# A change to a kernel

A Trainium2 kernel in Tile for eight cores. Each change is traced through the code before it is run; then its result is given, and at the end why.

## The inputs

From the reference program:

~~~python
D_MODEL = 1024
BATCH = 1
SEQ = 512
DEPTH = 1
CHUNK = 64
MIX_WIDTH = D_MODEL
CONV_W = MIX_WIDTH // 2
LRU_W = MIX_WIDTH - CONV_W
N_CONV_HEADS = 8
N_LRU_HEADS = 8
CONV_HD = CONV_W // N_CONV_HEADS
LRU_HD = LRU_W // N_LRU_HEADS
SHORT_CONV_K = 3
LRU_CONV_K = 4
LRU_C = 8.0
N_IN = 3 * CONV_W + 2 * LRU_W
PEER_HEADS = 8
PEER_TOPK = 16
N_KEYS = 128
N_EXPERTS = N_KEYS * N_KEYS
PEER_DK = 128
PEER_DK_HALF = PEER_DK // 2
PEER_BLOCK = 128
EPS = 1e-6
kernel_name = "hybrid_conv_rglru_peer_adaln_block"
_drawn_inputs = setup_float32
def setup_float32(seed: int = 0) -> dict:
    key = jax.random.key(0)
    ks = jax.random.split(key, 24)
    f32 = jnp.float32
    L = DEPTH
    def nrm(k, shape, scale):
        return jax.random.normal(k, shape, f32) * scale
    a8 = jax.random.uniform(ks[13], (L, N_LRU_HEADS, LRU_HD), f32, 0.9, 0.999)
    a_base = a8 ** (1.0 / LRU_C)
    lru_lambda = jnp.log(a_base) - jnp.log1p(-a_base)
    return {
        "x": nrm(ks[0], (BATCH, SEQ, D_MODEL), 1.0),
        "c": nrm(ks[1], (BATCH, D_MODEL), 1.0),
        "w_ada": nrm(ks[2], (L, D_MODEL, 6 * D_MODEL), 0.5 * D_MODEL ** -0.5),
        "b_ada": nrm(ks[3], (L, 6 * D_MODEL), 0.02),
        "norm1_g": 1.0 + nrm(ks[4], (L, D_MODEL), 0.02),
        "w_in": nrm(ks[5], (L, D_MODEL, N_IN), D_MODEL ** -0.5),
        "conv_a_w": nrm(ks[6], (L, SHORT_CONV_K, CONV_W), SHORT_CONV_K ** -0.5),
        "conv_b_w": nrm(ks[7], (L, LRU_CONV_K, LRU_W), LRU_CONV_K ** -0.5),
        "conv_b_b": nrm(ks[8], (L, LRU_W), 0.02),
        "w_r": nrm(ks[9], (L, N_LRU_HEADS, LRU_HD, LRU_HD), LRU_HD ** -0.5),
        "b_r": nrm(ks[10], (L, N_LRU_HEADS, LRU_HD), 0.02),
        "w_i": nrm(ks[11], (L, N_LRU_HEADS, LRU_HD, LRU_HD), LRU_HD ** -0.5),
        "b_i": nrm(ks[12], (L, N_LRU_HEADS, LRU_HD), 0.02),
        "lru_lambda": lru_lambda,
        "gn_a": 1.0 + nrm(ks[14], (L, CONV_W), 0.02),
        "gn_b": 1.0 + nrm(ks[15], (L, LRU_W), 0.02),
        "w_out": nrm(ks[16], (L, MIX_WIDTH, D_MODEL), MIX_WIDTH ** -0.5),
        "norm2_g": 1.0 + nrm(ks[17], (L, D_MODEL), 0.02),
        "w_q": nrm(ks[18], (L, D_MODEL, PEER_HEADS * PEER_DK), D_MODEL ** -0.5),
        "sub_keys": nrm(ks[19], (L, PEER_HEADS, 2, N_KEYS, PEER_DK_HALF), PEER_DK_HALF ** -0.5),
        "expert_u": nrm(ks[20], (L, N_EXPERTS, D_MODEL), D_MODEL ** -0.5),
        "expert_v": nrm(ks[21], (L, N_EXPERTS, D_MODEL), PEER_HEADS ** -0.5),
        "final_g": 1.0 + nrm(ks[22], (D_MODEL,), 0.02),
    }
def setup_float32(seed=0):
    import zlib
    import numpy as np
    out = dict(_drawn_inputs(seed))
    spreads = {}
    factors = {'norm1_g': 5.495,
     'conv_b_b': 3.281,
     'b_r': 53.912,
     'b_i': 48.931,
     'gn_a': 22.112,
     'gn_b': 53.321,
     'norm2_g': 29.417,
     'final_g': 22.299}
    for name, (base, spread) in spreads.items():
        noise = np.random.default_rng([zlib.crc32(name.encode()), seed]).standard_normal(out[name].shape)
        drawn = base * np.exp(spread * noise) if base else spread * noise
        out[name] = __import__('jax').numpy.asarray(drawn.astype(out[name].dtype))
    for name, factor in factors.items():
        out[name] = (out[name] * factor).astype(out[name].dtype)
    return out
def setup_inputs():
    return {k: jnp.asarray(v).astype(jnp.bfloat16) for k, v in setup_float32(0).items()}
~~~

## The kernel

This version passes the check below. Parts that the changes do not touch are left out, as marked.

~~~python
from concourse import mybir
import concourse.bass as bass
from concourse.masks import make_identity
ALL = ("core_a", "core_b", "hbm")
GROUPS = [list(range(8))]
BF = mybir.dt.bfloat16
HF = mybir.dt.float16
F32 = mybir.dt.float32
I32 = mybir.dt.int32
ACT = mybir.ActivationFunctionType
OP = mybir.AluOpType
AX = mybir.AxisListType
EPS = 1e-6
NEG = -3.0e38
def input_shard_spec():
    return {
        "w_ada": (None, None, ALL),
        "b_ada": (None, ALL),
        "conv_a_w": (None, None, ALL),
        "conv_b_w": (None, None, ALL),
        "conv_b_b": (None, ALL),
        "w_r": (None, ALL, None, None),
# ... lines 23 to 29 left out
def kernel(tc, ins, outs):
    nc = tc.nc
    V, S, T, G = nc.vector, nc.scalar, nc.tensor, nc.gpsimd
    def coll(dst, src, stream=None, **kw):
        with tc.collective(replica_groups=GROUPS, shared_outs=[dst], sems=1, stream=stream) as cc:
            (r,) = cc.sems
            inc = cc.remote_dma_broadcast_einops(dst, src, remote_sem=r, **kw)
            cc.wait_inc(r, inc, acquire=[dst])
    pid = nc.sync.partition_id()
    with tc.sbuf_pool(name="const", bufs=1) as cp, \
# ... lines 40 to 42 left out
        def pa(shape, dt):
            return pp.tile(shape, dt, tag="a", bufs=2, name="psa")
        def pb(shape, dt):
            return pp.tile(shape, dt, tag="b", bufs=2, name="psb")
        def pc(shape, dt):
            return pp.tile(shape, dt, tag="c", bufs=4, name="psc")
        def pu2(shape, dt):
            return pp.tile(shape, dt, tag="u", bufs=2, name="psu")
        idf = cp.tile([128, 128], F32, name="idf")
        make_identity(nc, idf[:])
        with tc.sbuf_pool(name="front", bufs=1) as fp:
            crow = fp.tile([9, 128], BF, name="crow")
# ... lines 55 to 57 left out
            rowsA = fp.tile([32, 128], BF, name="rowsA")
            V.memset(rowsA[:], 0.0)
            rowsB = fp.tile([16, 128], BF, name="rowsB")
            wri = fp.tile([128, 2, 64], BF, name="wri")
            cbr = fp.tile([128, 64], BF, name="cbr")
            fgrow = cp.tile([8, 128], BF, name="fgrow")
# ... lines 64 to 80 left out
            def depend(late, early):
                tc.add_manual_dep(late.ins, early.ins.name,
                                  mybir.DependencyInfo(mybir.DependencyClass.Sync, mybir.DependencyReason.DATA), reason="throttle")
            def bulk(out, in_, window=5):
                d = nc.sync.dma_start(out=out, in_=in_)
                for gd in gates_on:
                    depend(d, gd)
                if len(queue) >= window:
                    tc.add_manual_dep(d.ins, queue[-window].ins.name,
                                      mybir.DependencyInfo(mybir.DependencyClass.Sync, mybir.DependencyReason.DATA), reason="throttle")
                queue.append(d)
                return d
            xt = fp.tile([128, 4, 1024], BF, name="xt")
            def loadx(lo):
                for tt in lo:
                    bulk(xt[:, tt, :], ins["x"][0, tt * 128:(tt + 1) * 128, :])
            wada = wp.tile([128, 8, 768], BF, tag="w16", bufs=2, name="wada")
            for k in range(8):
                bulk(wada[:, k, :], ins["w_ada"][0, k * 128:(k + 1) * 128, :])
            win = fp.tile([128, 8, 5, 64], BF, name="win")
            secs = (1, 3, 2, 4, 0)
            def loadw(slot):
                bulk(win[:, :, slot, :], ins["w_in"][0, :, bass.ds(pid * 64 + secs[slot] * 512, 64)].rearrange("(k p) c -> p k c", p=128))
# ... lines 104 to 106 left out
            def uvtile(nm):
                return wp.tile([128, 1024], BF, tag="uv", bufs=16, name=nm)
            us = []
            xown = fp.tile([128, 2, 256], BF, name="xown")
            def loadu(n, win_=5):
                for i in range(len(us), n):
                    u = uvtile("u")
                    bulk(u[:], ins["expert_u"][0, i * 128:(i + 1) * 128, :], win_)
                    us.append(u)
            keys = fp.tile([128, 4, 2, 2, 64], BF, name="keys")
            wq = wp.tile([128, 8, 1024], BF, tag="w16", bufs=2, name="wq")
            def loadug(lo, hi, gate):
                for i in range(lo, hi):
                    u = uvtile("u")
                    depend(bulk(u[:], ins["expert_u"][0, i * 128:(i + 1) * 128, :], 3), gate)
                    us.append(u)
            def loadwq(lo, hi, gate):
                for k in range(lo, hi):
                    d = bulk(wq[:, k, :], ins["w_q"][0, k * 128:(k + 1) * 128, :], 3)
                    depend(d, gate)
            idh = cp.tile([128, 128], HF, name="idh")
            idb = cp.tile([128, 128], BF, name="idb")
            epst = cp.tile([128, 1], F32, name="epst")
            V.memset(epst[:], EPS)
            dum = cp.tile([128, 1], F32, name="dum")
            def preload(fn):
                S.activation(dum[:], epst[:], fn)
            preload(ACT.Tanh)
            ones = cp.tile([128, 256], BF, name="ones")
            V.memset(ones[:], 1.0)
            qpad = cp.tile([128, 8, 2, 64], HF, name="qpad")
            V.memset(qpad[:], 0.0)
            cin = fp.tile([128, 515], HF, name="cin")
            L = slice(64, 128)
            C = slice(0, 64)
            V.memset(cin[L, 0:3], 0.0)
            cina = fp.tile([128, 514], HF, name="cina")
# ... lines 144 to 146 left out
            id2 = cp.tile([128, 64], BF, name="id2")
            id4 = cp.tile([128, 32], F32, name="id4")
            pair = cp.tile([128, 4, 32], F32, name="pair")
# ... lines 150 to 153 left out
            def warm(n, tag="u"):
                pw = (pc if tag == "c" else pu2)([128, 256], F32)
                for _ in range(2 * n):
                    T.matmul(pw[:], ones[:, 0:128], ones[:], start=True, stop=True)
# ... lines 158 to 160 left out
            ch = fp.tile([128, 8], F32, name="ch")
            V.tensor_scalar(ch[:], cT[:, 0:8], 0.5, None, OP.mult)
            cth = fp.tile([128, 8], F32, name="cth")
            S.activation(cth[:], cT[:, 0:8], ACT.Tanh, scale=0.5)
            lam = fp.tile([128, 1], F32, name="lam")[L, :]
            V.tensor_copy(lam, cT[L, 8:9])
            sm = fp.tile([128, 10], F32, name="sm")
            V.tensor_scalar(sm[L, 0:1], lam, -1.0, None, OP.mult)
            V.tensor_tensor(sm[L, 1:2], sm[L, 0:1], lam, OP.max)
            cact = fp.tile([128, 8], HF, name="cact")
# ... lines 171 to 175 left out
            mhalf = cp.tile([128, 1], F32, name="mhalf")
# ... lines 177 to 179 left out
            par = cp.tile([128, 32], F32, name="par")
# ... lines 181 to 189 left out
            cbh = fp.tile([128, 1], BF, name="cbh")
# ... lines 191 to 194 left out
            hb = fp.tile([128, 2], F32, name="hb")
            V.tensor_tensor(hb[L, :], hbp[L, :], par[L, 15:17], OP.add)
            V.tensor_scalar(hb[L, :], hb[L, :], 0.5, None, OP.mult)
            wg = fp.tile([128, 4, 2, 64], HF, name="wg")
            dg = fp.tile([128, 4, 64], HF, name="dg")
            da = fp.tile([128, 3, 64], HF, name="da")
            for t in range(4):
                V.tensor_scalar(wg[L, t, :, :], wri[L, :, :], par[L, 17 + t:18 + t], None, OP.mult)
            ss = fp.tile([128, 4], F32, name="ss")
            xn = xt[:].bitcast(HF)
            rs = fp.tile([128, 4], F32, name="rs")
            xnT = fp.tile([128, 8, 512], HF, name="xnT")
            def xsq(tt, eng):
                junk = fp.tile([128, 1024], BF, tag="junk", bufs=2, name="junk")
                if eng is S:
                    S.activation(junk[:], xt[:, tt, :], ACT.Square, accum_out=ss[:, tt:tt + 1])
                else:
                    V.scalar_tensor_tensor(junk[:], xt[:, tt, :], 1.0, xt[:, tt, :], OP.mult, OP.mult, accum_out=ss[:, tt:tt + 1])
            def xscale(tt, r):
                V.tensor_scalar(xn[:, tt, :], xt[:, tt, :], r, None, OP.mult)
            def xtr(tt):
                pt = pc([128, 8, 128], HF)
                for dt in range(8):
                    T.transpose(pt[:, dt, :], xn[:, tt, dt * 128:(dt + 1) * 128], idh[:])
                return pt
            def xev(tt, pt, eng):
                if eng is S:
                    S.activation(xnT[:, :, tt * 128:(tt + 1) * 128], pt[:], ACT.Copy)
                else:
                    V.tensor_copy(xnT[:, :, tt * 128:(tt + 1) * 128], pt[:])
# ... lines 225 to 229 left out
            adaown = fp.tile([128, 6], F32, name="adaown")
            gada = V.tensor_tensor(adaown[:], ps[:], par[:, 0:6], OP.add)
            ada = cp.tile([128, 8, 6], F32, name="ada")
# ... lines 233 to 235 left out
            par2 = cp.tile([128, 16], F32, name="par2")
# ... lines 237 to 252 left out
            wout = wp.tile([128, 8, 1024], BF, tag="w16", bufs=2, name="wout")
# ... lines 254 to 268 left out
            UT = wp.tile([128, 8, 2048], BF, name="UT")
            ucount = [0]
            pend = []
            def ut(tag=None):
                i = ucount[0]
                ucount[0] += 1
                pt = (pc if tag == "c" else pu2)([128, 8, 128], BF)
                for dt in range(8):
                    T.transpose(pt[:, dt, :], us[i][:, dt * 128:(dt + 1) * 128], idb[:])
                pend.append((i, pt))
            def uc(eng):
                i, pt = pend.pop(0)
                if eng is S:
                    S.activation(UT[:, :, i * 128:(i + 1) * 128], pt[:], ACT.Copy)
                else:
                    V.tensor_copy(UT[:, :, i * 128:(i + 1) * 128], pt[:])
            rlast = [None]
            def rsqrt(nm, src, scale, n):
                w = fp.tile([128, 2, n], F32, tag="rw" + nm, bufs=1, name="rw" + nm)
                V.tensor_scalar(w[:, 0, :], src, scale, EPS, OP.mult, OP.add)
                rlast[0] = G.tensor_tensor(w[:, 1, :], w[:, 0, :], mhalf[:].to_broadcast([128, n]), OP.pow)
                return w[:, 1, :]
            act = wp.tile([128, 16, 8, 4, 16], BF, name="act")
            umm = []
            ust = {}
            def uone(h, i):
                n = i % 2
                if n == 0:
                    ust[0] = pc([128, 2, 256], F32)
                pu = ust[0]
                while ucount[0] < min(16, i + 3):
                    ut()
                    uc(S)
                for dt in range(8):
                    mm = T.matmul(pu[:, n, :], UT[:, dt, i * 128:(i + 1) * 128], H[:, h, :, dt, :], start=(dt == 0), stop=(dt == 7))
                umm.append(mm)
                if n == 1:
                    S.activation(act[:, i - 1:i + 1, :, 2 * h:2 * h + 2, :].rearrange("p i r t q -> p i r (t q)"),
                                 pu[:].rearrange("p i (r t) -> p i r t", r=8), ACT.Gelu)
            def uphase(h, lo, hi):
                for i in range(2 * lo, 2 * hi):
                    uone(h, i)
            A1 = cp.tile([128, 8], F32, name="A1")
            V.scalar_tensor_tensor(A1[:], sc1, 1.0, par[:, 6:14], OP.add, OP.mult)
            sh1h = cp.tile([128, 8], HF, name="sh1h")
            wins = fp.tile([128, 8, 5, 64], HF, name="wins")
            V.tensor_copy(sh1h[:], sh1)
            A2 = cp.tile([128, 8], F32, name="A2")
            V.scalar_tensor_tensor(A2[:], sc2, 1.0, par2[:, 0:8], OP.add, OP.mult)
            def wscale(lo):
                for k in range(8):
                    if lo and k in (1, 4, 7):
                        S.activation(wins[:, k, lo:lo + 2, :], win[:, k, lo:lo + 2, :], ACT.Copy, scale=A1[:, k:k + 1])
                    else:
                        V.tensor_scalar(wins[:, k, lo:lo + 2, :], win[:, k, lo:lo + 2, :], A1[:, k:k + 1], None, OP.mult)
            zbp = pa([128, 4], F32)
            def zbias(c, m, w):
                for k in range(8):
                    T.matmul(zbp[0:m, c:c + 1], w(k), sh1h[:, k:k + 1], start=(k == 0), stop=(k == 7))
# ... lines 328 to 331 left out
            zb = fp.tile([128, 4], F32, name="zb")
# ... lines 333 to 339 left out
            HS = (slice(0, 256), slice(256, 512))
            def ft(nm, dt=F32, shape=(128, 512)):
                return fp.tile(list(shape), dt, name=nm)
            Z = slice(0, 256)
# ... lines 344 to 349 left out
            def zmm(h, lo):
                z = pc([128, 256], F32)
                for k in range(8):
                    T.matmul(z[:], wins[:, k, lo:lo + 2, :].rearrange("p a b -> p (a b)"), xnT[:, k, HS[h]], start=(k == 0), stop=(k == 7))
                return z
            def gates_mm(h):
                ri = pc([128, 2, 256], F32)
                for w in range(2):
                    for t in range(4):
                        T.matmul(ri[L, w, :], wg[L, t, w, :], cin[L, 256 * h + t:256 * h + t + 256], start=(t == 0), stop=(t == 3))
                xp = pa([128, 256], F32)
                for t in range(4):
                    T.matmul(xp[L, :], dg[L, t, :], cin[L, 256 * h + t:256 * h + t + 256], start=(t == 0), stop=False)
                T.matmul(xp[L, :], cbr[64:65, :], ones[64:65, :], start=False, stop=True)
                return ri, xp
            def ga_tr(h, ri):
                S.activation(tr[L, Z], ri[L, 0, :], ACT.Tanh, scale=0.5, bias=hb[L, 0:1])
                S.activation(ti[L, Z], ri[L, 1, :], ACT.Tanh, scale=0.5, bias=hb[L, 1:2])
            def ga_av(h):
                S.activation(av[L, Z], tr[L, Z], ACT.Exp, scale=sn, bias=sn)
                S.activation(th[L, Z], tr[L, Z], ACT.Tanh, scale=sp, bias=sp)
            def ga_gt(h):
                S.activation(gt[L, Z], gp[L, Z], ACT.Tanh, scale=0.7978845608028654 * 0.044715)
            def gate_dve(h, xp):
                V.scalar_tensor_tensor(iu[L, Z], ti[L, Z], 1.0, xp[L, :], OP.add, OP.mult)
                V.tensor_tensor(m2[L, Z], av[L, Z], av[L, Z], OP.mult)
                V.scalar_tensor_tensor(m2[L, Z], m2[L, Z], 1.0, th[L, Z], OP.add, OP.mult)
            def ev_cin(h, z1):
                V.tensor_scalar(cin[L, 3 + 256 * h:259 + 256 * h], z1[L, :], zb[L, 0:1], None, OP.add)
            def ev_gc(h, z1):
                S.activation(gc[C, Z], z1[C, :], ACT.Identity, bias=zb[C, 0:1])
            def ev_gr(h, z2):
                V.tensor_scalar(gr[L, Z], z2[L, :], zb[L, 1:2], None, OP.add)
            def ev_sq(h, z2):
                S.activation(gp[L, Z], z2[L, :], ACT.Square, bias=zb[L, 1:2])
            def ev_gp(h):
                V.scalar_tensor_tensor(gp[L, Z], gp[L, Z], 1.0 / 0.044715, gr[L, Z], OP.add, OP.mult)
            def ev_cina(h, z2):
                V.scalar_tensor_tensor(cina[C, 2 + 256 * h:258 + 256 * h], z2[C, :], zb[C, 1:2], gc[C, Z], OP.add, OP.mult)
            def zcmm(h):
                zc = pc([64, 2, 256], F32)
                for k in range(8):
                    T.matmul(zc[:, 0, :], wins[:, k, 4, :], xnT[:, k, HS[h]], start=(k == 0), stop=(k == 7))
                for t in range(3):
                    T.matmul(zc[:, 1, :], da[C, t, :], cina[C, 256 * h + t:256 * h + t + 256], start=(t == 0), stop=(t == 2))
                return zc
            def ev_gt(h):
                return V.scalar_tensor_tensor(gt[L, Z], gt[L, Z], 1.0, gr[L, Z], OP.add, OP.mult)
            def msqrt(h):
                S.activation(m2[L, Z], m2[L, Z], ACT.Sqrt, scale=0.25)
            def ev_z3(h, zc):
                S.activation(z3s[C, Z], zc[:, 0, :], ACT.Identity, bias=zb[C, 2:3])
            def lru_a(h):
                V.tensor_tensor(iu[L, Z], iu[L, Z], m2[L, Z], OP.mult)
            def lru_s(h):
                V.tensor_tensor_scan(hs[L, HS[h]], av[L, Z], iu[L, Z], 0.0 if h == 0 else hs[L, 255:256], OP.mult, OP.add)
            def lru_b(h, zc):
                V.tensor_tensor(Y[C, HS[h]], zc[:, 1, :], z3s[C, Z], OP.mult)
                V.scalar_tensor_tensor(Y[L, HS[h]], hs[L, HS[h]], 0.5, gt[L, Z], OP.mult, OP.mult)
            def ynorm_a(h):
                yt = pa([128, 256], F32)
                for t in range(2):
                    tt = h * 2 + t
                    T.transpose(yt[:, t * 128:(t + 1) * 128], Y[:, tt * 128:(tt + 1) * 128], idf[:])
                return yt
            def ynorm_s(h, yt):
                ysq = fp.tile([128, 256], F32, tag="ysq", bufs=2, name="ysq")
                S.activation(ysq[:], yt[:], ACT.Square)
                return ysq
            def ynorm_r(h, ysq):
                ys = fp.tile([128, 4], F32, tag="ys", bufs=2, name="ys")
                V.tensor_reduce(out=ys[:], in_=ysq[:].rearrange("p (a b) -> p a b", b=64), axis=AX.X, op=OP.add)
                if h == 0:
                    return rsqrt("y", ys[:], 1.0 / 64, 4)
                S.activation(ys[:], ys[:], ACT.Sqrt, scale=1.0 / 64, bias=epst[:])
                return ys[:]
            def ynorm_b(h, yt, rv):
                if h:
                    V.reciprocal(rv, rv)
                g = V.tensor_tensor(yn[:, HS[h]].rearrange("p (a b) -> p a b", b=64), yt[:].rearrange("p (a b) -> p a b", b=64),
                                    rv.unsqueeze(2).to_broadcast([128, 4, 64]), OP.mult)
                coll(yr[:, HS[h]], yn[:, HS[h]], stream="pf"[h], rearrange="R (S p) f -> S (R p) f", sizes=dict(S=8))
                return g
            x1 = ft("x1", F32, (128, 2, 256))
            h2s = [cp.tile([128, 8, 32], HF, name="h2_%d" % h) for h in range(2)]
            H = wp.tile([128, 2, 8, 8, 32], HF, name="H")
            x1F = cp.tile([128, 4, 128], F32, name="x1F")
            def yback(h):
                yT = pa([128, 2, 8, 16], HF)
                for t in range(2):
                    tt = h * 2 + t
                    T.transpose(yT[:, t, :, :].rearrange("p r q -> p (r q)"), yr[:, tt * 128:(tt + 1) * 128], idh[:])
                yTs = fp.tile([128, 8, 2, 16], HF, name="yTs%d" % h)
                V.tensor_tensor(yTs[:].rearrange("p r t q -> p t r q"), yT[:],
                                par2[:, 8:16].unsqueeze(1).unsqueeze(3).to_broadcast([128, 2, 8, 16]), OP.mult)
                return yTs
            def mix_mm(h, yTs):
                po = pc([128, 256], F32)
                for r in range(8):
                    for qd in range(4):
                        T.matmul(po[qd * 32:(qd + 1) * 32, :], yTs[:, r, :, :].rearrange("p t q -> p (t q)"),
                                 wout[:, r, qd * 256:(qd + 1) * 256], start=(r == 0), stop=(r == 7), skip_group_check=True,
                                 tile_position=(0, qd * 32))
                return po
            def mix_x(h, po):
                V.tensor_tensor(x1[:, h, :], po[:], g1b[:], OP.mult)
                V.tensor_tensor(x1[:, h, :], x1[:, h, :], xown[:, h, :], OP.add)
            def mix_s(h):
                s2 = fp.tile([128, 1], F32, name="s2_%d" % h)
                jk2 = fp.tile([128, 256], BF, tag="jk2", bufs=1, name="jk2")
                S.activation(jk2[:], x1[:, h, :], ACT.Square, accum_out=s2[:])
                return s2
            def norm2(h, s2):
                sps = pa([128, 1], F32)
                T.matmul(sps[:], pair[:].rearrange("p a b -> p (a b)"), s2[:], start=True, stop=True)
                return sps
            def norm2r(h, sps):
                if h == 0:
                    r2 = fp.tile([128, 1], F32, name="r2")
                    S.activation(r2[:], sps[:], ACT.Sqrt, scale=1.0 / 1024, bias=epst[:])
                    V.reciprocal(r2[:], r2[:])
                    return r2[:]
                return rsqrt("n", sps[:], 1.0 / 1024, 1)
            def norm2b(h, r2):
                xn2 = fp.tile([128, 256], HF, tag="xn2", bufs=2, name="xn2")
                V.tensor_scalar(xn2[:], x1[:, h, :], r2, None, OP.mult)
                return xn2
            def h2_t(h, xn2):
                pT = pa([128, 2, 4, 32], HF)
                for j in range(2):
                    T.transpose(pT[:, j, :, :].rearrange("p a b -> p (a b)"), xn2[:, j * 128:(j + 1) * 128], idh[:])
                return pT
            def h2_e(h, pT):
                hv = fp.tile([128, 4, 2, 32], F32, tag="hv", bufs=1, name="hv")
                V.tensor_tensor(hv[:], pT[:].rearrange("p j a b -> p a j b"),
                                A2[:].rearrange("p (a j) -> p a j", j=2).unsqueeze(3).to_broadcast([128, 4, 2, 32]), OP.mult)
                g = V.tensor_tensor(h2s[h][:], hv[:].rearrange("p a j b -> p (a j) b"), sh2.unsqueeze(2).to_broadcast([128, 8, 32]), OP.add)
                coll(H[:, h, :, :, :].rearrange("p r d t -> p r (d t)"), h2s[h][:].rearrange("p d t -> p (d t)"), stream="pf"[h], repeat="R p f -> S p R f")
                return g
            z1a = zmm(0, 0)
            ev_cin(0, z1a)
            ev_gc(0, z1a)
            z2a = zmm(0, 2)
            zbias(1, 128, lambda k: win[:, k, 2:4, :].rearrange("p a b -> p (a b)"))
            zbias(2, 64, lambda k: win[:, k, 4, :])
            xsq(3, S)
            ri0, xp0 = gates_mm(0)
            xsq(2, V)
            V.tensor_copy(zb[:, 1:2], zbp[:, 1:2])
            V.tensor_copy(zb[0:64, 2:3], zbp[0:64, 2:3])
            ev_sq(0, z2a)
            for t in range(1, 4):
                V.tensor_scalar(da[C, t - 1, :], idf[C, 0:64], par[C, 17 + t:18 + t], None, OP.mult)
            ut()
            rsw = rsqrt("x", ss[:, 2:4], 1.0 / 1024, 2)
            rsgate = rlast[0]
            gpid = nc.gpsimd.partition_id()
            def xown_load(hh):
                for qd in range(4):
                    for t2 in range(2):
                        depend(G.dma_start(out=xown[qd * 32 + t2 * 16:qd * 32 + t2 * 16 + 16, hh, :],
                                    in_=ins["x"][0, bass.ds(gpid * 16 + (hh * 2 + t2) * 128, 16), qd * 256:(qd + 1) * 256]), rsgate)
            xown_load(0)
            ev_gr(0, z2a)
            ev_gp(0)
            ev_cina(0, z2a)
            ga_tr(0, ri0)
            ga_av(0)
            ga_gt(0)
            xscale(2, rsw[:, 0:1])
            xscale(3, rsw[:, 1:2])
            zc0 = zcmm(0)
            pt2 = xtr(2)
            pt3 = xtr(3)
            gate_dve(0, xp0)
            ev_gt(0)
            uc(V)
            xev(2, pt2, V)
            msqrt(0)
            ev_z3(0, zc0)
            xev(3, pt3, S)
            preload(ACT.Tanh)
            ut()
            ut()
            z1b = zmm(1, 0)
            lru_a(0)
            lru_s(0)
            lru_b(0, zc0)
            yt0 = ynorm_a(0)
            z2b = zmm(1, 2)
            uc(V)
            ev_cin(1, z1b)
            ysq0 = ynorm_s(0, yt0)
            ev_gc(1, z1b)
            rv0 = ynorm_r(0, ysq0)
            uc(V)
            ri1, xp1 = gates_mm(1)
            ev_gr(1, z2b)
            ev_sq(1, z2b)
            gy0 = ynorm_b(0, yt0, rv0)
            ev_gp(1)
            ev_cina(1, z2b)
            ga_tr(1, ri1)
            ga_av(1)
            ga_gt(1)
            zc1 = zcmm(1)
            loadug(8, 13, gy0)
            gate_dve(1, xp1)
            rsgate = ev_gt(1)
            xown_load(1)
            yT0 = yback(0)
            msqrt(1)
            ev_z3(1, zc1)
            gps = pc([128, 256], F32)
            for j in range(2):
                for qd in range(4):
                    T.matmul(gps[qd * 32:(qd + 1) * 32, j * 128:(j + 1) * 128], g1c[:, qd * 2 + j:qd * 2 + j + 1].to_broadcast([128, 32]),
                             idf[:], start=True, stop=True, skip_group_check=True, tile_position=(0, qd * 32))
            S.activation(g1b[:], gps[:], ACT.Copy)
            lru_a(1)
            po0 = mix_mm(0, yT0)
            keyT = cp.tile([128, 8, 128], BF, name="keyT")
            kp = pc([128, 8, 128], BF)
            kv = keys[:].rearrange("n a c h d -> n (a c) (h d)")
            for s in range(8):
                T.transpose(kp[:, s, :], kv[:, s, :], idb[:])
            ut()
            mix_x(0, po0)
            s20 = mix_s(0)
            lru_s(1)
            V.tensor_tensor(Y[C, HS[1]], zc1[:, 1, :], z3s[C, Z], OP.mult)
            sps0 = norm2(0, s20)
            r20 = norm2r(0, sps0)
            S.activation(keyT[:], kp[:], ACT.Copy)
            ut()
            xn20 = norm2b(0, r20)
            V.scalar_tensor_tensor(Y[L, HS[1]], hs[L, HS[1]], 0.5, gt[L, Z], OP.mult, OP.mult)
            pT0 = h2_t(0, xn20)
            ut('c')
            yt1 = ynorm_a(1)
            gh0 = h2_e(0, pT0)
            ysq1 = ynorm_s(1, yt1)
            uc(S)
            rv1 = ynorm_r(1, ysq1)
            ut("c")
            ut()
            uc(S)
            preload(ACT.Gelu)
            gy1 = ynorm_b(1, yt1, rv1)
            loadwq(0, 8, gy1)
            uc(V)
            ut("c")
            ut("c")
            ut()
            uc(V)
            uc(V)
            uone(0, 0)
            uc(V)
            uc(S)
            uc(S)
            yT1 = yback(1)
            uone(0, 1)
            po1 = mix_mm(1, yT1)
            mix_x(1, po1)
            s21 = mix_s(1)
            ut()
            uone(0, 2)
            uc(V)
            sps1 = norm2(1, s21)
            r21 = norm2r(1, sps1)
            uone(0, 3)
            xn21 = norm2b(1, r21)
            pT1 = h2_t(1, xn21)
            gh1 = h2_e(1, pT1)
            loadug(13, 16, gh1)
            uone(0, 4)
            blk = cp.tile([128, 8, 16], F32, name="blk")
            oneh8 = cp.tile([8, 8, 16], F32, name="oneh8")
            gFs = cp.tile([128, 2, 128], F32, name="gFs")
            g2row = cp.tile([8, 128], F32, name="g2row")
            fgr = cp.tile([8, 128], F32, name="fgr")
            iotan = cp.tile([128, 128], I32, name="iotan")
            G.iota(iotan[:], pattern=[[1, 128]], base=0, channel_multiplier=0)
            iotab = cp.tile([128, 128], BF, name="iotab")
            iotax = cp.tile([128, 16, 64], BF, name="iotax")
            G.tensor_copy(iotax[:], iotan[:, 0:16].unsqueeze(2).to_broadcast([128, 16, 64]))
            code = cp.tile([128, 54], I32, name="code")
            G.iota(code[:, 0:16], pattern=[[1, 16]], base=0, channel_multiplier=0)
            G.iota(code[:, 16:24], pattern=[[1, 8]], base=16, channel_multiplier=0)
            G.iota(code[:, 24:34], pattern=[[16, 2], [1, 5]], base=32, channel_multiplier=0)
            G.iota(code[:, 34:46], pattern=[[16, 4], [1, 3]], base=64, channel_multiplier=0)
            G.iota(code[:, 46:54], pattern=[[16, 8]], base=128, channel_multiplier=0)
            selw = cp.tile([128, 240], BF, name="selw")
            G.memset(selw[:], 0.0)
            mask2 = cp.tile([128, 2], BF, name="mask2")
            G.memset(mask2[:], 0.0)
            G.memset(mask2[0:64, 0:1], 1.0)
            G.memset(mask2[64:128, 1:2], 1.0)
            qps = [pa([128, 8, 64], F32) for _ in range(2)]
            for k in range(8):
                for hh in range(2):
                    for h in range(2):
                        c0 = hh * 64 + h * 32
                        T.matmul(qps[hh][c0:c0 + 32, :, :].rearrange("p a b -> p (a b)"), h2s[h][:, k, :], wq[:, k, hh * 512:(hh + 1) * 512],
                                 start=(k == 0), stop=(k == 7), skip_group_check=True, tile_position=(0, c0))
            V.tensor_copy(iotab[:], iotan[:])
            V.tensor_copy(qpad[0:64, :, 0, :], qps[0][0:64, :, :])
            S.activation(qpad[64:128, :, 1, :], qps[1][64:128, :, :], ACT.Copy)
            uone(0, 5)
            qTs = [pa([128, 4, 128], HF) for _ in range(2)]
            for s in range(8):
                T.transpose(qTs[s // 4][:, s % 4, :], qpad[:, s, :, :].rearrange("p a b -> p (a b)"), idh[:])
            qbd = cp.tile([128, 8, 128], HF, name="qbd")
            V.tensor_copy(qbd[:, 0:4, :], qTs[0][:])
            V.tensor_copy(qbd[:, 4:8, :], qTs[1][:])
            uone(0, 6)
        with tc.sbuf_pool(name="back", bufs=1, reuse_waits="tile") as bp:
            vs = []
            vdma = []
            for i in range(16):
                v = uvtile("v")
                d = nc.sync.dma_start(out=v[:], in_=ins["expert_v"][0, i * 128:(i + 1) * 128, :])
                if i == 0:
                    depend(d, umm[0])
                vs.append(v)
                vdma.append(d)
            pk = bp.tile([128, 8, 128], F32, name="pk")
            for half in range(2):
                sc = pa([128, 4, 128], F32)
                for s4 in range(4):
                    s = half * 4 + s4
                    T.matmul(sc[:, s4, :], qbd[:, s, :], keyT[:, s, :], start=True, stop=True)
                V.scalar_tensor_tensor(pk[:, half * 4:half * 4 + 4, :].bitcast(I32), sc[:].bitcast(I32), ~0x7F,
                                       iotan[:].unsqueeze(1).to_broadcast([128, 4, 128]), OP.bitwise_and, OP.bitwise_or)
            top = bp.tile([128, 8, 16], F32, name="top")
            def topk(dst, src, shape, tag, segs):
                for s0 in range(0, segs, 2):
                    tmp = {}
                    for s in (s0, s0 + 1):
                        V.max(dst[:, s, 0:8], src[:, s, :])
                    for s in (s0, s0 + 1):
                        tmp[s] = bp.tile(shape, F32, tag=tag, bufs=2, name=tag)
                        V.match_replace(tmp[s][:], dst[:, s, 0:8], src[:, s, :], NEG)
                    for s in (s0, s0 + 1):
                        V.max(dst[:, s, 8:16], tmp[s][:])
            topk(top, pk, [128, 128], "pk2", 8)
            tv = bp.tile([128, 4, 2, 16], F32, name="tv")
            V.tensor_scalar(tv[:].bitcast(I32).rearrange("p a b c -> p (a b c)"), top[:].bitcast(I32).rearrange("p a b -> p (a b)"), ~0x7F, None, OP.bitwise_and)
            tii = bp.tile([128, 128], I32, name="tii")
            V.tensor_scalar(tii[:], top[:].bitcast(I32).rearrange("p a b -> p (a b)"), 0x7F, None, OP.bitwise_and)
            tib = bp.tile([128, 4, 2, 16], BF, name="tib")
            V.tensor_copy(tib[:].rearrange("p a b c -> p (a b c)"), tii[:])
            tibt = bp.tile([128, 16, 128], BF, tag="oa", bufs=2, name="tibt")
            tibx = tibt[:].rearrange("p a b -> p (a b)").rearrange("p (w r s) -> p w r s", w=2, r=16)
            cand = bp.tile([128, 4, 54], F32, name="cand")
            va, vb = tv[:, :, 0, :], tv[:, :, 1, :]
            V.tensor_tensor(cand[:, :, 0:16], vb, va[:, :, 0:1].to_broadcast([128, 4, 16]), OP.add)
            V.tensor_tensor(cand[:, :, 16:24], vb[:, :, 0:8], va[:, :, 1:2].to_broadcast([128, 4, 8]), OP.add)
            V.tensor_tensor(cand[:, :, 24:34].rearrange("p a (r q) -> p a r q", q=5), vb[:, :, 0:5].unsqueeze(2).to_broadcast([128, 4, 2, 5]),
                            va[:, :, 2:4].unsqueeze(3).to_broadcast([128, 4, 2, 5]), OP.add)
            V.tensor_tensor(cand[:, :, 34:46].rearrange("p a (r q) -> p a r q", q=3), vb[:, :, 0:3].unsqueeze(2).to_broadcast([128, 4, 4, 3]),
                            va[:, :, 4:8].unsqueeze(3).to_broadcast([128, 4, 4, 3]), OP.add)
            V.tensor_tensor(cand[:, :, 46:54], va[:, :, 8:16], vb[:, :, 0:1].to_broadcast([128, 4, 8]), OP.add)
            cpk = bp.tile([128, 4, 54], F32, name="cpk")
            V.scalar_tensor_tensor(cpk[:].bitcast(I32), cand[:].bitcast(I32), ~0xFF,
                                   code[:].unsqueeze(1).to_broadcast([128, 4, 54]), OP.bitwise_and, OP.bitwise_or)
            best = bp.tile([128, 4, 16], F32, name="best")
            topk(best, cpk, [128, 54], "cpk2", 4)
            bi = best[:].bitcast(I32).rearrange("p a b -> p (a b)")
            bv = bp.tile([128, 4, 16], F32, name="bv")
            V.tensor_scalar(bv[:].bitcast(I32).rearrange("p a b -> p (a b)"), bi, ~0xFF, None, OP.bitwise_and)
            be = bp.tile([128, 4, 16], F32, name="be")
            V.tensor_tensor(be[:], bv[:], bv[:, :, 0:1].to_broadcast([128, 4, 16]), OP.subtract)
            uone(0, 7)
            uone(0, 8)
            uone(0, 9)
            uone(0, 10)
            uone(0, 11)
            uone(0, 12)
            for w in range(1):
                S.activation(tibx[:, w, :, :].rearrange("p r (a s) -> p a r s", a=4),
                             tib[:, :, w, :].unsqueeze(3).to_broadcast([128, 4, 16, 16]), ACT.Copy)
            uone(0, 13)
            for w in range(1, 2):
                S.activation(tibx[:, w, :, :].rearrange("p r (a s) -> p a r s", a=4),
                             tib[:, :, w, :].unsqueeze(3).to_broadcast([128, 4, 16, 16]), ACT.Copy)
            S.activation(be[:], be[:], ACT.Exp)
            val = bp.tile([128, 3, 64], BF, name="val")
            rq = bp.tile([128, 2, 64], I32, name="rq")
            V.tensor_scalar(rq[:, 0, :], bi, 4, 15, OP.logical_shift_right, OP.bitwise_and)
            V.tensor_scalar(rq[:, 1, :], bi, 15, None, OP.bitwise_and)
            rqb = bp.tile([128, 2, 64], BF, name="rqb")
            V.tensor_copy(rqb[:], rq[:])
            oht = bp.tile([128, 16, 128], BF, tag="ob", bufs=2, name="oht")
            ohv = oht[:].rearrange("p a b -> p (a b)").rearrange("p (w r s) -> p w r s", w=2, r=16)
            ohs = [ohv[:, w, :, :] for w in range(2)]
            for w in range(2):
                V.tensor_tensor(ohs[w], rqb[:, w, :].unsqueeze(1).to_broadcast([128, 16, 64]), iotax[:], OP.is_equal)
            for w in range(2):
                V.tensor_tensor(ohs[w], ohs[w], tibx[:, w, :, :], OP.mult)
            with nc.allow_low_precision("one-hot sums are exact"):
                for w in range(2):
                    for n in (8, 4, 2):
                        V.tensor_tensor(ohs[w][:, 0:n, :], ohs[w][:, 0:n, :], ohs[w][:, n:2 * n, :], OP.add)
                    V.tensor_tensor(val[:, w, :], ohs[w][:, 0, :], ohs[w][:, 1, :], OP.add)
            bs = bp.tile([128, 4], F32, name="bs")
            V.tensor_reduce(out=bs[:], in_=be[:], axis=AX.X, op=OP.add)
            V.reciprocal(bs[:], bs[:])
            V.tensor_tensor(val[:, 2, :].rearrange("p (a b) -> p a b", a=4), be[:], bs[:].unsqueeze(2).to_broadcast([128, 4, 16]), OP.mult)
            vpad = bp.tile([128, 3, 2, 64], BF, name="vpad")
            for w in range(3):
                V.tensor_tensor(vpad[:, w, :, :], val[:, w, :].unsqueeze(1).to_broadcast([128, 2, 64]),
                                mask2[:].unsqueeze(2).to_broadcast([128, 2, 64]), OP.mult)
            uphase(0, 7, 8)
            uphase(1, 0, 2)
            uone(1, 4)
            sp3 = pa([128, 3, 64], F32)
            for w in range(3):
                T.matmul(sp3[:, w, :], vpad[:, w, :, :].rearrange("p a b -> p (a b)"), id2[:], start=True, stop=True)
            sel = bp.tile([128, 3, 64], F32, name="sel")
            V.tensor_copy(sel[:], sp3[:])
            selb = bp.tile([128, 64], BF, name="selb")
            V.tensor_copy(selb[:], sel[:, 1, :])
            GGs = [None] * 4
            gst = {}
            def onehots(tt):
                oa = bp.tile([128, 16, 128], BF, tag="oa", bufs=2, name="oa")
                ob = bp.tile([128, 16, 128], BF, tag="ob", bufs=2, name="ob")
                gs = bp.tile([128, 8, 16, 16], BF, tag="gs", bufs=2, name="gs")
                gst[tt] = (oa, ob, gs)
                for q8 in range(2):
                    t0 = tt * 16 + q8 * 8
                    if not (tt == 0 and q8 == 0):
                        G.tensor_tensor(ob[:, q8 * 8:(q8 + 1) * 8, :], iotab[:].unsqueeze(1).to_broadcast([128, 8, 128]),
                                        selb[:, t0:t0 + 8].unsqueeze(2).to_broadcast([128, 8, 128]), OP.subtract)
            def gates(tt, q4):
                oa, ob, gs = gst[tt]
                if tt == 0 and q4 < 2:
                    for p in range(q4 * 4, q4 * 4 + 4):
                        V.tensor_scalar(ob[:, p, :], iotab[:], sel[:, 1, p:p + 1], None, OP.is_equal)
                elif q4 % 2 == 0:
                    o8 = ob[:, q4 * 4:q4 * 4 + 8, :]
                    V.tensor_scalar(o8, o8, 0.0, None, OP.is_equal)
                pg = pu2([128, 4, 128], F32)
                for q in range(4):
                    p = q4 * 4 + q
                    t = tt * 16 + p
                    V.tensor_scalar(oa[:, p, :], iotab[:], sel[:, 0, t:t + 1], sel[:, 2, t:t + 1], OP.is_equal, OP.mult)
                    T.matmul(pg[:, q, :], ob[:, p, :], oa[:, p, :], start=True, stop=True)
                dst = gs[:, :, :, q4 * 4:(q4 + 1) * 4].rearrange("p s i q -> p q (s i)")
                S.activation(dst, pg[:], ACT.Copy)
                if q4 == 3:
                    GG = bp.tile([128, 8, 16, 16], BF, tag="GG", bufs=2, name="GG")
                    coll(GG[:].rearrange("p r i q -> p r (i q)"), gs[:].rearrange("p r i q -> p r (i q)"), rearrange="R p S f -> S p R f")
                    GGs[tt] = GG
            onehots(0)
            uone(1, 5)
            uone(1, 6)
            gates(0, 0)
            uone(1, 7)
            uone(1, 8)
            gates(0, 1)
            onehots(1)
            uone(1, 9)
            gates(0, 2)
            uone(1, 10)
            gates(0, 3)
            uone(1, 11)
            gates(1, 0)
            uone(1, 12)
            gates(1, 1)
            G.tensor_copy(oneh8[:], idf[0:8, 0:8].unsqueeze(2).to_broadcast([8, 8, 16]))
# ... lines 822 to 824 left out
            g2h = cp.tile([8, 128], BF, name="g2h")
            S.activation(g2h[:], fps[:], ACT.Copy)
            g2d = nc.dram_tensor("g2d", [8, 128], BF)
            g2w = nc.sync.dma_start(out=g2d[:, :], in_=g2h[:])
            g2b = bp.tile([128, 1024], BF, name="g2b")
            depend(nc.sync.dma_start(out=g2b[:], in_=g2d[:, :].flatten().unsqueeze(0).to_broadcast([128, 1024])), g2w)
            S.activation(fgr[:], fgrow[:], ACT.Copy)
            uone(1, 13)
            gF = pc([128, 2, 128], F32)
            T.matmul(gF[:, 0, :], oneh8[:].rearrange("a b c -> a (b c)"), g2row[:], start=True, stop=True)
# ... lines 835 to 841 left out
            gates(1, 2)
            uone(1, 14)
            gates(1, 3)
            uone(1, 15)
            with nc.allow_low_precision("one-hot sums are exact"):
                V.tensor_reduce(out=selw[:, 112:128], in_=idf[:].rearrange("a (r p) -> a p r", p=16), axis=AX.X, op=OP.add)
            V.tensor_copy(blk[:], selw[:, 112:128].unsqueeze(1).to_broadcast([128, 8, 16]))
            def mkcoef(tt):
                coef = bp.tile([128, 16, 8, 16], BF, tag="coef", bufs=2, name="coef")
                V.tensor_tensor(coef[:], act[:, :, :, tt, :], GGs[tt][:].rearrange("p r i q -> p i r q"), OP.mult)
                return coef
            prts = {}
            fst = {}
            def fin_x(tt):
                pf = pa([128, 128], F32)
                T.matmul(pf[:], idf[:], x1F[:, tt, :], start=True, stop=False, skip_group_check=True)
                fst[tt] = pf
            def fin_a(tt):
# ... lines 860 to 868 left out
                else:
                    xf = bp.tile([128, 128], F32, tag="xf", bufs=2, name="xf")
                    V.tensor_tensor(xf[:], pf[:], gFs[:, 0, :], OP.mult)
                    V.tensor_tensor(xf[:], xf[:], x1F[:, tt, :], OP.add)
                jk = bp.tile([128, 128], F32, tag="jk", bufs=2, name="jk")
                sf = bp.tile([128, 1], F32, tag="sf", bufs=2, name="sf")
                fo = S.activation(jk[:], xf[:], ACT.Square, accum_out=sf[:])
                fst[tt] = (xf, sf, fo)
            def fin_b(tt):
# ... lines 878 to 880 left out
                rf = bp.tile([128, 1], F32, tag="rf", bufs=2, name="rf")
                S.activation(rf[:], pr[:], ACT.Sqrt, scale=1.0 / 1024, bias=epst[:])
                V.reciprocal(rf[:], rf[:])
                of = bp.tile([128, 128], BF, tag="of", bufs=2, name="of")
                fo = V.scalar_tensor_tensor(of[:], xf[:], rf[:], gFs[:, 1, :], OP.mult, OP.mult)
                og = bp.tile([128, 1024], BF, tag="og", bufs=2, name="og")
# ... lines 887 to 890 left out
            def fin_o(tt):
                return nc.sync.dma_start(out=outs[0][0, tt * 128:(tt + 1) * 128, :], in_=ogs[tt][:])
            def send(part, pv, hf):
                c = slice(hf * 512, hf * 512 + 512)
                (V.tensor_copy if hf == 0 else (lambda o, i_: S.activation(o, i_, ACT.Copy)))(part[:, c], pv[hf][:])
            def mmv(dst, coef, i, c0, c1):
                T.matmul(dst, coef[:, i, :, :].rearrange("p r q -> p (r q)"), vs[i][:, c0:c1], start=(i == 0), stop=(i == 15))
            coef = mkcoef(0)
            for tt in range(3):
                pv = [pc([128, 512], F32) for _ in range(2)]
                part = bp.tile([128, 1024], BF, tag="part", bufs=2, name="part")
                prt = bp.tile([128, 1024], BF, tag="prt", bufs=2, name="prt")
# ... lines 903 to 922 left out
            part = bp.tile([128, 1024], BF, tag="part", bufs=2, name="part")
            prt = bp.tile([128, 1024], BF, tag="prt", bufs=2, name="prt")
# ... lines 925 to 941 left out
~~~

## The check

Each version is built for the chip and then run in the instruction-level simulator with its race detector on. The run must end, and the outputs must be finite and agree with the reference within bounds. A version can fail by a data race, a semaphore race, a deadlock, NaN or inf, wrong values, a read of memory that it has not written, or a refusal by the build. The simulator fills memory that was never written with NaN and refuses most reads of bytes that still belong to an earlier tile. Tile gives a tile its slot at its first write; tiles of one tag take their slots in the order in which the code first writes them, while other ready work may be reordered; a deadlock over slots is found when the kernel is built. The race detector takes semaphore waits and drains, with what follows from them, as order. Queue order serves between TensorE's matmuls and transposes, except in the row-tile case below; on another engine it does not order a compute instruction's write after an earlier compute instruction's read, whatever the distance. It also counts as data races, when nothing orders them, two engines on one PSUM bank and 32-partition quadrant, reads included; two matmuls from different row tiles of one tiling mode into one bank and quadrant; and two Pool instructions in which different Q7 cores both read or both write the same 16 partitions, the cores being counted from each operand's start partition. A wait on an engine's compute instruction covers its earlier compute instructions. Most reads of SBUF or PSUM bytes last written under another tensor's name are refused, padding included.

## Change 1, to the kernel above

~~~diff
--- before.py
+++ after.py
@@ -588,9 +588,11 @@
             ut('c')
             yt1 = ynorm_a(1)
             gh0 = h2_e(0, pT0)
+            uc(S)
             ysq1 = ynorm_s(1, yt1)
-            uc(S)
             rv1 = ynorm_r(1, ysq1)
+            ut()
+            uc(V)
             ut("c")
             ut()
             uc(S)
@@ -598,14 +600,11 @@
             gy1 = ynorm_b(1, yt1, rv1)
             loadwq(0, 8, gy1)
             uc(V)
-            ut("c")
+            uone(0, 0)
+            uc(V)
             ut("c")
             ut()
             uc(V)
-            uc(V)
-            uone(0, 0)
-            uc(V)
-            uc(S)
             uc(S)
             yT1 = yback(1)
             uone(0, 1)
~~~

### Trace

1. The diff, hunk by hunk.
   - Hunk 1a: `uc(S)` moves from after `ysq1` to before it. It touches `pend`, a PSUM tile of `ut`, and `UT`.
   - Hunk 1b: adds `ut()` (tag "u") and `uc(V)` after `rv1`.
   - Hunk 2a: after `loadwq` and the kept `uc(V)`, one `ut("c")` goes, and `uone(0, 0)` and `uc(V)` come in.
   - Hunk 2b: below `ut()` and `uc(V)`, the lines `uc(V)`, `uone(0, 0)`, `uc(V)`, `uc(S)` go. One `uc(S)` stays before `yback(1)`.

2. State on entry to hunk 1. Printed earlier: `ut()` makes i0, `uc(V)` pops it; two `ut()` make i1 and i2, two `uc(V)` pop them; then `ut()`, `ut()`, `ut('c')` make i3 (u), i4 (u), i5 (c). So `ucount[0]` is 6 and `pend` holds 3, 4, 5. Left-out lines could hold further calls; step 6 checks whether that matters.

3. New order, by hand. `uc(S)` pops 3. `ut()` makes i6 (u). `uc(V)` pops 4. `ut("c")` makes i7. `ut()` makes i8 (u). `uc(S)` pops 5. `uc(V)` pops 6. `uone(0, 0)`. `uc(V)` pops 7. `ut("c")` makes i9. `ut()` makes i10 (u). `uc(V)` pops 8. `uc(S)` pops 9. Then `yback(1)`.

4. Do the slots deadlock? Tag "u" has 2: i6 needs i3, popped first by the moved `uc(S)`; i8 needs i4, popped just before; i10 needs i6, popped after `gy1`; the later i11 needs i8, popped before `yback(1)`. Tag "c" has 4: the first writes run kp, i5, i7, `ust`, i9, po1. i9 needs kp, read by the earlier `S.activation(keyT[:], kp[:], ACT.Copy)`; po1 needs i5, popped. The next `ust` at `uone(0, 2)` needs i7, popped. No cycle appears.

5. Does the earlier `uone(0, 0)` read ready data? It reads `UT[:, dt, 0:128]`, written by the pop of i0. `H[:, 0]` is filled by the collective in `h2_e(0, pT0)`, which precedes it. `while ucount[0] < min(16, i + 3)` asks for 3, and the count is 9, so the loop does not run. This closes.

6. Do the pops still match the pushes? Old hunk region: pushes i6 to i10 (5), pops 3 to 10 (8), so `pend` is empty at `yback(1)`. New region: 5 pushes, 7 pops, so `pend` still holds 10. By diff alone, pushes are +1 −1 and pops +1 −2: one pop fewer. `ucount[0]` is unchanged afterwards, so the `while` loops in `uone` make as many calls as before. The passing version had to write all 16 blocks of `UT` before the last `uone(0, 15)`, and a seventeenth pop would have raised on an empty list. So left-out calls cannot supply the missing one.

7. Following the lag. `ut()` makes i11; `uone(0, 2)`; `uc(V)` pops 10, leaving 11. The next `uc` calls are only those inside `uone`. At `uone(0, 10)`: 12 < 13, so `ut()` makes i12 and `uc(S)` pops 11. At i = 11: makes 13, pops 12. At i = 12: makes 14, pops 13. At i = 13: makes 15, pops 14. At i = 14 the count is 16, so nothing runs. `pend` keeps (15, pt) for good.

8. Who writes block 15? `uone(0, 14)` reads block 14, popped at i = 13. `uphase(0, 7, 8)` then calls `uone(0, 15)`, whose stationary operand is `UT[:, dt, 1920:2048]`. The only printed writers of `UT` are the two lines in `uc`, indexed by the popped i, and 15 is never popped. These bytes have no writer before the read. The matmul feeds `pu[:, 1, :]`, then Gelu into `act`, for h = 0 and again at `uone(1, 15)`.

9. Remaining places. The orphan i15 is written by transposes only; no reader holds its "u" slot, so the later `pg` tiles of `gates` can follow once those transposes finish. Its `us[15]` was appended by `loadug(13, 16, gh1)` before use. Engines are legal: VectorE and ScalarE read PSUM and write SBUF bf16.

10. Weighing. The slots hold, and no new unordered access shows. The one fault is certain on every schedule: `uone(0, 15)` reads a block of `UT` that nothing ever writes. With unwritten memory filled with NaN, a non-finite result would be the consequence, but the unwritten read comes first. The forecast is a failure by a read of never-written memory.

Verdict before the run: it reads memory that it has not written, or goes out of bounds (chance of passing: 2 in 100).

### Result

The version read memory that it had not written, or went out of bounds.

~~~text
concourse.bass_interp.WorkerFailure: Worker process crashed during simulation: 1 (exit code 1), 2 (exit code 1), 3 (exit code 1), 4 (exit code 1), 5 (exit code 1), 6 (exit code 1), 7 (exit code 1), 8 (exit code 1)
Worker 1 raised RuntimeError: Attempt to read data for sbuf tensor UT_385 (id: 59) accessed memory that's uninitialized
(The other workers' errors are in this exception's `raised`, and on stderr.)
~~~

## Trying a fix

Steps 6 to 8 found it: the change leaves one pop fewer, so block 15 stays in `pend`, and `UT[:, :, 1920:2048]`, part of the message's `UT_385`, has no writer when `uone(0, 15)` reads it. One more `uc(S)` before `yback(1)` pops block 10 there.

~~~diff
--- before.py
+++ after.py
@@ -607,4 +607,5 @@
             uc(V)
             uc(S)
+            uc(S)
             yT1 = yback(1)
             uone(0, 1)
~~~

The changed region now has five pushes and eight pops, so `pend` is empty at `yback(1)` and each later `ut()` is followed by its own pop through block 15. Block 10 exists before the added call, so the list is not empty there, and its "u" slot is released earlier. No tile or byte of space is added. The remaining risk is a second fault from the earlier `uone(0, 0)`, which the failed read hid; its inputs and slots check out. Chance of passing: 93 in 100.

The patched version passed the check.

The run confirms that one more `uc(S)` before `yback(1)` passes the check; it gives no measure of overlap, and the patched version was not run on a chip. The patch cures the fault: block 15 now gets its writer. It restores one of the removed lines and gives up the later pop of block 10; the earlier `uone(0, 0)` stays. A second `uc(V)` after `uone(0, 2)` is another place, untested.

## Why change 1 failed

The rule is the check's: each byte that a matmul reads must have been written before. For `UT` the writer comes from a Python list, so a push writes nothing until its own pop runs. Before the change the pops between `gh0` and `yback(1)` emptied `pend`, and each later `ut()` was followed by the pop of its own block, up to the last one made inside `uone(0, 13)`.

A chip would be harmed: by the code, leftover SBUF bytes would enter expert block 15's products and Gelu, for both token halves (not run).

The trace in hindsight. The forecast was right, by the true cause. Steps 7 and 8 decided it. One count is false. Step 6 says "pops +1 −2"; leaving out the moved `uc(S)`, the diff adds two `uc(V)` and removes `uc(V)`, `uc(V)`, `uc(S)`, so +2 −3. The net of one pop fewer stands, as do its 8 and 7. Steps 2 and 7 assumed no `ut` or `uc` call in the left-out lines; step 6 argued from the passing kernel's sixteen pops. The results bear that out: `UT` was left partly unwritten, and the patched version, with one more `uc(S)`, passes.

To carry over. When a change reorders pushes and pops on a Python list that steers tile copies, count both to the last trip: one lost pop can surface only at the final block, as a read of bytes that nothing wrote.
